# A change to a kernel

A Trainium2 kernel in raw Bass. Each change is traced through the code before it is run; then its result is given, and at the end why.

## The inputs

From the reference program:

~~~python
D_MODEL = 1024
BATCH = 1
SEQ = 256
DEPTH = 2
DEC_BATCH = 8
DEC_SEQ = 8
PAST_LEN = 2048
PAGE_SIZE = 128
D_MIX = D_MODEL
D_A = D_MIX // 2
N_A = 64
H_A = D_A // N_A
D_B = D_MIX - D_A
H_B = 4
DK_B = D_B // H_B
R_W = 64
R_A = 64
R_G = 128
RWKV_COLS = 3 * D_A + R_W + R_A + R_G
MLSTM_COLS = 4 * D_B + 2 * H_B
IN_COLS = RWKV_COLS + MLSTM_COLS
RWKV_SPLITS = [D_A, 2 * D_A, 3 * D_A, 3 * D_A + R_W, 3 * D_A + R_W + R_A]
MLSTM_SPLITS = [2 * D_B, 3 * D_B, 4 * D_B, 4 * D_B + H_B]
CONV_W = 4
CHUNK = 64
D_FF = 2816
ALPHA = (2.0 * DEPTH) ** 0.25
BETA = (8.0 * DEPTH) ** -0.25
LN_EPS = 1e-5
GN_EPS = 64e-5
MH_EPS = 1e-6
kernel_name = 'hymba_rwkv7_mlstm_macaron_deepnorm_step'
~~~

The reference program's inputs, by name, type and shape:

~~~text
x_prompt: float32 [1, 256, 1024]
x_sample: float32 [8, 8, 1024]
state_shift: float32 [2, 8, 1792]
state_wkv: float32 [2, 8, 8, 64, 64]
state_conv: float32 [2, 8, 3, 1024]
state_C: float32 [2, 8, 4, 128, 128]
state_n: float32 [2, 8, 4, 128]
state_m: float32 [2, 8, 4]
ffn1_wg: float32 [2, 1024, 2816]
ffn1_wu: float32 [2, 1024, 2816]
ffn1_wd: float32 [2, 2816, 1024]
ln1_g: float32 [2, 1024]
ln1_b: float32 [2, 1024]
w_in: float32 [2, 1024, 3848]
mu_shift: float32 [2, 1792]
w0: float32 [2, 512]
w2: float32 [2, 64, 512]
a0: float32 [2, 512]
a2: float32 [2, 64, 512]
g2: float32 [2, 128, 512]
k_k: float32 [2, 512]
k_a: float32 [2, 512]
r_k: float32 [2, 8, 64]
gn_g: float32 [2, 512]
gn_b: float32 [2, 512]
conv_w: float32 [2, 4, 1024]
conv_b: float32 [2, 1024]
i_bias: float32 [2, 4]
f_bias: float32 [2, 4]
mh_g: float32 [2, 512]
w_out: float32 [2, 1024, 1024]
ln2_g: float32 [2, 1024]
ln2_b: float32 [2, 1024]
ffn2_wg: float32 [2, 1024, 2816]
ffn2_wu: float32 [2, 1024, 2816]
ffn2_wd: float32 [2, 2816, 1024]
ln3_g: float32 [2, 1024]
ln3_b: float32 [2, 1024]
~~~

## The kernel

This version passes the check below. Parts that the changes do not touch are left out, as marked.

~~~python
import math
from contextlib import ExitStack
import concourse.bass as bass
from concourse import mybir
ALU = mybir.AluOpType
ACT = mybir.ActivationFunctionType
F32 = mybir.dt.float32
F32R = mybir.dt.float32r
AX_X = mybir.AxisListType.X
P = 128
NEG = -1e30
E_HALF = math.exp(-0.5)
class Signal:
    def __init__(self, sem, n, head=0):
        self.sem, self.n, self.head = sem, n, head
    def by(self, L, k):
        return L * self.n + (self.head + k)
def hymba_kernel(nc, I, O):
    DEPTH, DM, FF = I["ffn1_wg"].shape
    TP = I["x_prompt"].shape[1]
    SB, ST, _ = I["x_sample"].shape
    TS = SB * ST
    T = TP + TS
    HA, NA = I["state_wkv"].shape[2:4]
    HB, DK = I["state_C"].shape[2:4]
# ... lines 26 to 35 left out
    NPC = TP // CH
    NCH = NPC + 1
    NJ = DA // P
    NRW = 3 * NJ + 2
    NQK = 2 * DB // P
# ... lines 41 to 44 left out
    SEG = LEAD + ST
    S0C = LEAD + TP
    W = S0C + SB * SEG
    NTT = 3
    TT = [(0, P), (P, P), (2 * P, TS)]
    assert T == 320 and TP == 2 * P and NA == CH == TS and 2 * NA == P == DK and RW == CH and KT == 8 and ST == 8
# ... lines 51 to 61 left out
    MT = (*(("v", h) for h in range(HB)), ("o", 0), ("o", 1), *(("qk", n) for n in range(NQK)), ("o", 2), ("o", 3))
    MCOL = {"qk": 0, "v": NQK, "o": NQK + HB}
# ... lines 64 to 66 left out
    with ExitStack() as ctx:
# ... lines 68 to 75 left out
        ring = sb("ring", [P, 2 * RS * KT * P])
# ... lines 77 to 83 left out
        spare = sb("spare", [P, 2 * KT * T])
# ... lines 85 to 97 left out
        segneg = sb("segneg", [HB, TS])
# ... lines 99 to 116 left out
        scratch = sb("scratch", [P, SCW])
        OPEN = 2 * NFF * T
        def area(at, *dims, rows=P, of=scratch):
            n = math.prod(dims)
            assert at + n <= of.shape[1], (at, dims)
            v = of[0:rows, at:at + n]
            if len(dims) == 1:
                return v
            names = " ".join(f"d{i}" for i in range(len(dims)))
            return v.rearrange(f"p ({names}) -> p {names}", **{f"d{i}": d for i, d in enumerate(dims)})
# ... lines 127 to 138 left out
        xrows = area(OPEN, NTT, DM)
        last_rows = area(0, 2, DM, of=spare)
        token_var, token_sd, token_root, token_shift = (area(17408 + 8 * i, NTT) for i in range(4))
        token_parts = area(17440, NTT, 2, 6)
        token_stats = area(17480, NTT, 2)
        zflat = z[:, :, :].rearrange("p a b -> p (a b)")
        gatew = area(OPEN + 2 * P, KT, CH // 2)
        gate_parts = area(0, T, of=zflat)
# ... lines 147 to 153 left out
        cols = area(3952, NTT, 5, HB)
# ... lines 155 to 169 left out
        qk = area(12744, NQK, T)
# ... lines 171 to 173 left out
        e2 = area(4 * T, NJ, T, of=zflat)
        pq_wide = area(16584, NQK - 1, W)
        pq_last = area(0, 1, W, of=zflat)
        pq = [pq_wide[:, n, :] for n in range(NQK - 1)] + [pq_last[:, 0, :]]
        NCQ = 3
        cq = [area((1 + i) * W, W, of=zflat) for i in range(NCQ)]
        scores = area(21064, NCH, NJ, 2, 2, CH)
        uv = area(16584, NCH, NJ, 2, CH)
        bkh = area(0, NJ, NCH, 2, CH, of=spare)
        ati = area(2560, NCH, NJ, CH, of=spare)
        t1 = area(2560 + NCH * NJ * CH, NCH, NJ, CH, of=spare)
# ... lines 185 to 193 left out
        sdec = area(9736, NJ, NA)
        rsb = area(9992, NJ, NA)
        ysq = area(10248, NJ, NA)
        rsb_s = area(20168, NJ, NA)
        ctail = area(9224, 2, P, rows=5 * END_BLOCK)
# ... lines 199 to 204 stand in the diff
        wkv_rows = area(6144, SB, NJ // 2, P, of=ring)
        C0 = raw[:, :, :].rearrange("p h (b e) -> p h b e", b=SB)
        OWN = SB // 2 * ST
        qm = area(15304, HB, SB * (OWN + ST))
# ... lines 209 to 215 stand in the diff
        def by_head(t):
            return [t[..., q * NA:(q + 1) * NA] for q in range(2)]
        bktm = [by_head(area(2560, SB, P, of=spare)), [area(20424, SB, NA), area(4314, SB, NA)],
                by_head(area(0, SB, P, of=spare)), by_head(area(15304, SB, P))]
        wkv_out = area(5384, SB, NJ, NA)
# ... lines 221 to 223 left out
        bank = [ctx.enter_context(nc.psum_tensor(f"bank{i}", [P, 512], F32)) for i in range(8)]
# ... lines 225 to 230 left out
        rows_in = [signal(f"rows_in{n}", 0, 16) for n in range(NTT)]
# ... lines 232 to 288 left out
        cols_turned = signal("cols_turned", 1)
        cols_ready = signal("cols_ready", 1)
        kv_turned = signal("kv_turned", 2 * NTT)
        kv_ready = signal("kv_ready", 2 * NTT)
        og_ready = signal("og_ready", 1)
        tile_mm = signal("tile_mm", NTT)
        wlog_ready = signal("wlog_ready", NTT)
        wexp_ready = signal("wexp_ready", NTT)
        tile_w = signal("tile_w", NTT)
        num_mm = signal("num_mm", NTT)
        num_ready = signal("num_ready", NTT)
        caug_ready = signal("caug_ready", 2)
# ... lines 301 to 305 left out
        hmean_ready = signal("hmean_ready", 2)
        hsq_ready = signal("hsq_ready", 2)
        hvar_ready = signal("hvar_ready", 2)
        hsd_ready = signal("hsd_ready", 2)
        h_ready = signal("h_ready", 2)
        vmask_ready = signal("vmask_ready", HB // 2)
        left_mm = signal("left_mm", 13)
        left_done = signal("left_done", 13)
# ... lines 314 to 319 left out
        NLV = [6] * NPC + [3]
        NSTEP = sum(NLV)
        t1_mm = signal("t1_mm", NSTEP - NCH)
        t1_ready = signal("t1_ready", NSTEP)
        x_mm = signal("x_mm", NSTEP)
        x_copied = signal("x_copied", NSTEP)
        side_mm = signal("side_mm", 19)
        side_copied = signal("side_copied", 19 - (NCH + 1) // 2)
# ... lines 328 to 364 left out
        y_out = signal("y_out", 0, 32 * NTT)
# ... lines 366 to 369 left out
        def seqs(ap):
            s = ap.shape
            names = " ".join(f"q{i}" for i in range(len(s) - 1))
            return ap.rearrange(f"{names} (b t) -> {names} b t", t=ST)
# ... lines 374 to 390 left out
        def heads4(b, at=0):
# ... lines 392 to 435 left out
        def gate_columns(pe, L):
# ... lines 437 to 440 left out
            for n in range(NTT):
# ... lines 442 to 446 left out
            for h in range(0, HB, 2):
                own = (2 * 5 + 1) * HB + h
                last = pe.matmul(bank[4][PART[1], own:own + 1], row[:, 2, 2 * P:T], sel[:, h + 1, 0:1],
                                 start=True, stop=True)
            last.then_inc(cols_turned.sem, 1)
        def keys_of_tile(pe, L, n):
# ... lines 453 to 456 left out
            for h in range(HB):
                last = turn(pe, bank[4 + n][0:rows, h * DK:(h + 1) * DK], qk[:, HB + h, at:at + rows])
                if n == 2 and h % 2 == 0:
                    last = turn(pe, bank[4 + n][PART[1], h * DK:(h + 1) * DK], qk[:, HB + h + 1, at:at + rows])
# ... lines 461 to 471 left out
            last.then_inc(kv_turned.sem, 1)
        def tile_scores(pe, L, n):
            at, rows, _ = tile_views(n)
            if n == 0:
# ... lines 476 to 483 stand in the diff
                        pe.transpose(bank[b][:, h * rows:(h + 1) * rows],
                                     cols[0:rows, n, i, h:h + 1].broadcast_to([rows, P]), ident[0:rows, 0:rows])
            for h in range(HB):
# ... lines 487 to 492 stand in the diff
        def add_of(h):
            b, at = (6, h) if h < 3 else (5, 1)
            return bank[b][:, at * (DK + 1):(at + 1) * (DK + 1)]
        def tile_values(pe, L, n):
# ... lines 497 to 503 stand in the diff
                    pe.matmul(num_of(h, rows), qh[:, h, 0:rows], Caug[:, h, :], start=False, stop=True)
            for h in range(HB):
                last = pe.matmul(add_of(h), kt[0:rows, n, h, :], va[0:rows, n, h, :], start=True, stop=True)
            last.then_inc(num_mm.sem, 1)
        def samples_at(h):
            return slice(h // 2 * (DK + 1), h // 2 * (DK + 1) + DK)
# ... lines 510 to 516 stand in the diff
                last.then_inc(inter_mm.sem, 1)
            pe.wait_ge(qm_ready.sem, qm_ready.by(L, h + 2))
            for b in range(SB // 2):
                for q in range(2):
                    for half in range(2):
                        at = half * (SB // 2) * (OWN + ST) + b * OWN
                        pe.matmul(bank[4][(2 * q + half) * OWN:(2 * q + half + 1) * OWN, samples_at(h)],
                                  qm[:, h + q, at:at + OWN], C0[:, h + q, half * (SB // 2) + b, :],
                                  start=(b == 0), stop=False, skip_group_check=True)
            for q, part in enumerate(PART):
                last = pe.matmul(bank[4][part, h // 2 * (DK + 1):(h // 2 + 1) * (DK + 1)], wexp[0:TS, h + q, 0:TS],
# ... lines 528 to 541 stand in the diff
            if kind == "C":
                g, half, q = i // 4, i // 2 % 2, i % 2
                pe.wait_ge(vmask_ready.sem, vmask_ready.by(L, g + 1))
# ... lines 545 to 551 stand in the diff
            elif kind == "N":
                for h in range(HB):
                    last = pe.matmul(b[:, h * SB:(h + 1) * SB], kt[0:TS, 2, h, :], bmask[0:TS, :],
                                     start=True, stop=True)
            else:
                pe.wait_ge(left_done.sem, left_done.by(L, u))
                last = turn(pe, b[0:HB + SB * HB, 0:P], nout[:, :])
# ... lines 559 to 565 stand in the diff
            return k - (NCH + 1) // 2 if k >= KEYS else 1 + max(0, k - VALUES) // 2
        def side_bank(k):
            return bank[5] if VALUES <= k < KEYS and (k - VALUES) % 2 else bank[7]
        def side(pe, L, k):
            if k == 0:
                pe.wait_ge(kv_ready.sem, kv_ready.by(L, 4))
            elif VALUES + 2 <= k <= KEYS and (k - VALUES) % 2 == 0:
                pe.wait_ge(tokens_copied.sem, tokens_copied.by(L, (k - VALUES) // 2))
            elif k == KEYS:
                pe.wait_ge(tokens_copied.sem, tokens_copied.by(L, (NCH + 1) // 2))
            elif k == VALUES + 1:
                pe.wait_ge(kv_ready.sem, kv_ready.by(L, 2 * NTT))
            else:
                pe.wait_ge(side_copied.sem, side_copied.by(L, copied_by_scalar(k)))
# ... lines 580 to 582 left out
            elif k < KEYS:
# ... lines 584 to 589 left out
            elif k < RVS:
                if k == KEYS:
                    pe.wait_ge(bkh_ready.sem, bkh_ready.by(L, 1))
                for j in range(NJ):
                    last = pe.transpose(b[:, j * P:(j + 1) * P],
                                        bkh[:, j, k - KEYS, :, :].rearrange("p s t -> p (s t)"), ident[:, :])
            elif k < ENDS:
                for n, c in enumerate(RV[k - RVS]):
# ... lines 598 to 629 left out
        def product(pe, L, n):
            lv, c = LEVELS[n]
            pe.wait_ge(x_copied.sem, x_copied.by(L, max(LEVELS.index((lv - 1, c)) + 1, NCH - 1)))
# ... lines 633 to 674 left out
        def samples_memory_products(pe, L, j):
            if j == 0:
                pe.wait_ge(side_copied.sem, side_copied.by(L, copied_by_scalar(NSIDE)))
            sums = bank[3][:, :].rearrange("p (j s t) -> p j s t", j=NJ, s=2)
            for b in range(SB):
                for q, part in enumerate(PART):
                    last = pe.matmul(sums[part, j, :, b * ST:(b + 1) * ST], s0[part, b, j, :],
                                     ar[part, j, NPC, :, b * ST:(b + 1) * ST], start=True, stop=True)
# ... lines 683 to 707 left out
        def samples_memory_after(pe, L, i):
            j = MEMORIES[i]
            if i == 0:
                pe.wait_ge(left_done.sem, left_done.by(L, NLEFT))
# ... lines 712 to 720 left out
        def recurrence(pe, L):
            for c in range(NPC):
                if c == 0:
                    pe.wait_ge(x_copied.sem, x_copied.by(L, NSTEP))
                    pe.wait_ge(side_copied.sem, side_copied.by(L, copied_by_scalar(ENDS)))
# ... lines 726 to 791 left out
        def tensor_mixers(pe, L):
# ... lines 793 to 803 left out
            tile_scores(pe, L, 0)
            pe.wait_ge(score_ready.sem, score_ready.by(L, 2 * NCH))
            for n in range(NSTEP):
# ... lines 807 to 810 left out
                    if n > NCH:
                        grow(pe, L, n - 1)
                if n in SIDE_AT:
                    side(pe, L, SIDE_AT.index(n))
# ... lines 815 to 821 stand in the diff
                    if LEFT_AT[u] == n:
# ... lines 823 to 832 stand in the diff
            if t == 0:
                act.wait_ge(vec_ready.sem, vec_ready.by(L, 1))
            b, mu = bank[t % RS], vec[:, V_MU + n:V_MU + n + 1]
            act.activation(tails[:, :, n], b[:, TP - 1:T:ST], ACT.Copy)
            act.activation(rm[:, n, 1:TP], b[:, 0:TP - 1], ACT.Identity, scale=mu)
            act.activation(seqs(rm[:, n, TP:T])[:, :, 1:ST], seqs(b[:, TP:T])[:, :, 0:ST - 1], ACT.Identity,
                           scale=mu).then_inc(prev_ready.sem, 1)
        def mlstm_tile_out(act, L, t):
# ... lines 841 to 847 left out
            else:
                act.activation(pq[n][:, LEAD:S0C], b[:, 0:TP], ACT.Copy)
                act.activation(hist(pq[n])[:, :, LEAD:SEG], seqs(b[:, TP:T]), ACT.Copy)
                last = act.activation(ends[:, :, :, n], b[:, TP - ST:T].rearrange("p (s t) -> p s t", t=ST)[
                    :, :, ST - LEAD:ST], ACT.Copy)
            last.then_inc(out_ready.sem, 1)
        def silu_of(act, L, n):
            act.wait_ge(conv_ready.sem, conv_ready.by(L, n + 1))
            c = cq[n % NCQ]
            act.activation(qk[:, n, 0:TP], c[:, 0:TP], ACT.Silu)
            act.activation(seqs(qk[:, n, TP:T]), hist(c)[:, :, 0:ST], ACT.Silu).then_inc(qk_ready.sem, 1)
# ... lines 859 to 877 left out
        def first_exponents(act, L):
            act.preload_act_table_set("natural_log_exp_and_others")
            act.wait_ge(absf_ready.sem, absf_ready.by(L, 1))
            act.activation(row[:, 2, :], row[:, 2, :], ACT.Exp, scale=-1.0)
            act.wait_ge(cum_ready.sem, cum_ready.by(L, 1))
            act.activation(e1[:, :, :], cum[:, :, :], ACT.Exp, scale=-E_HALF).then_inc(exp_ready.sem, 1)
        def logarithms(act, L):
# ... lines 885 to 889 left out
            act.activation(kksq[:, :, :], kksq[:, :, :], ACT.Exp, scale=-0.5).then_inc(kk_norm.sem, 1)
        def second_exponents(act, L):
            act.wait_ge(cumx_ready.sem, cumx_ready.by(L, 1))
            act.activation(e2[:, :, :], e2[:, :, :], ACT.Exp, scale=-E_HALF).then_inc(exp_ready.sem, 1)
            act.activation(lw[:, :, :], cum[:, :, :], ACT.Exp, scale=E_HALF).then_inc(exp_ready.sem, 1)
        def copy_gate_columns(act, L):
            act.wait_ge(cols_turned.sem, cols_turned.by(L, 1))
            act.activation(n0[:, :, :], bank[4][:, 64:64 + SB * HB].rearrange("p (b h) -> p b h", b=SB), ACT.Copy)
            for n in range(NTT):
# ... lines 899 to 901 left out
                act.activation(cols[0:rows, n, 0:2, :], src[:, 0:2, :], ACT.Exp)
                act.activation(cols[0:rows, n, 2:kept, :], src[:, 2:kept, :], ACT.Copy)
            own = (2 * 5 + 1) * HB
            last = act.activation(cols[PART[1], 2, 1, 0:HB:2], bank[4][PART[1], own:own + HB:2], ACT.Exp)
# ... lines 906 to 917 left out
        def copy_values(act, L, n):
            rows = TT[n][1]
            act.wait_ge(kv_turned.sem, kv_turned.by(L, NTT + n + 1))
# ... lines 921 to 930 left out
        def output_gains(act, L, first, last):
            for h in range(first, last):
                gained = act.activation(og[:, h, :], og[:, h, :], ACT.Identity, scale=vec[:, V_MH + h:V_MH + h + 1])
            if last == HB:
# ... lines 935 to 948 stand in the diff
                        "p (h d) -> p h d", h=2), ACT.Copy)
                last.then_inc(num_ready.sem, 1)
                return
            act.activation(num[0:rows, n, 0:3, :], bank[4][0:rows, 0:3 * (DK + 1)].rearrange("p (h d) -> p h d", h=3),
                           ACT.Copy)
# ... lines 954 to 966 stand in the diff
                hsd_ready.sem, 1)
        def copy_side(act, L, k):
            act.wait_ge(side_mm.sem, side_mm.by(L, k + 1))
            b = side_bank(k)
            if k < VALUES:
                last = act.activation(tail[:, :], b[0:(SB + 1) * NRW, 0:P], ACT.Copy)
            elif k < KEYS:
# ... lines 974 to 976 left out
            elif k < RVS:
                last = act.activation(bkt[k - KEYS][:, :, :, :].rearrange("p j q n -> p (j q n)"), b[:, :], ACT.Copy)
            elif k < ENDS:
                chunks_ = RV[k - RVS]
                last = act.activation(yr[:, slot(chunks_[0]):slot(chunks_[-1]) + 1, :, :].rearrange(
                    "p c j v -> p (c j v)"), b[:, 0:len(chunks_) * NJ * NA], ACT.Copy)
            elif k < MEMS:
                for i, (s0_, s1_) in enumerate(END_ROWS):
                    rows = slice(0, (s1_ - s0_) * END_BLOCK)
# ... lines 986 to 991 stand in the diff
        def copy_growth(act, L, n):
            lv, c = LEVELS[n]
            act.wait_ge(x_mm.sem, x_mm.by(L, n + 1))
            for q in range(2):
# ... lines 996 to 1015 left out
        def scalar_recurrence(act, L, split_hi):
            for c in range(NPC):
# ... lines 1018 to 1034 left out
                if c == 0:
                    act.wait_ge(left_done.sem, left_done.by(L, NLEFT))
# ... lines 1037 to 1055 left out
        def scalar_mixers(act, L, split_hi):
            act.drain()
            output_gains(act, L, 0, 2)
            for n in range(NTT):
                copy_keys(act, L, n)
            for n in range(NTT):
                copy_values(act, L, n)
                if n == 0:
                    output_gains(act, L, 2, HB)
            act.preload_act_table_set("natural_log_exp_and_others")
            for n in range(NSTEP):
                if n < NCH:
                    copy_growth(act, L, n)
# ... lines 1069 to 1090 stand in the diff
            return t.rearrange("p j (c t) -> p j c t", t=CH)
        def col(at, j):
            return vec[:, at + j:at + j + 1]
        def level_mask(lv):
            return bcast(lvmask[:, lv, :].rearrange("p (o t) -> p o t", o=1), 1, NJ)
        def presets(dve, L):
# ... lines 1097 to 1100 left out
            dve.tensor_tensor(rm[:, :, TP:T:ST], bank[6][:, 0:NRW * SB].rearrange("p (b n) -> p n b", b=SB),
# ... lines 1102 to 1120 left out
        def gate_sums(dve, L):
# ... lines 1122 to 1132 left out
            dve.tensor_copy(row[:, 2, TP:T], g_[:, TP:T])
            dve.drain()
            tt(lim[:, 0:1], b_[:, P - 1:P], m_[:, P - 1:P], ALU.add)
            tt(row[:, 2, TP:T:ST], g_[:, TP:T:ST], lim[:, 8:8 + SB], ALU.max)
            dve.drain()
            dve.tensor_tensor_scan(m_[:, P:TP], ones[0:HB, :], g_[:, P:TP], lim[:, 0:1], ALU.mult, ALU.max)
            dve.tensor_tensor_scan(m_[:, TP:T], segneg[:, :], row[:, 2, TP:T], 0.0, ALU.add, ALU.max)
            dve.drain()
            tt(lim[:, 1:2], b_[:, TP - 1:TP], m_[:, TP - 1:TP], ALU.add)
            tt(lim[:, 16:16 + SB], b_[:, TP + ST - 1:T:ST], m_[:, TP + ST - 1:T:ST], ALU.add)
            ts(row[:, 5, :], m_, -1.0, None, ALU.mult)
            ts(row[:, 6, P:TP], m_[:, P:TP], -1.0, lim[:, 0:1], ALU.mult, ALU.add)
            per_seq = lambda ap: bcast(ap.rearrange("h (b t) -> h b t", t=1), 2, ST)
            tt(seqs(row[:, 6, TP:T]), per_seq(lim[:, 8:8 + SB]), seqs(m_[:, TP:T]), ALU.subtract)
# ... lines 1147 to 1149 left out
            stt(out=seqs(row[:, 2, TP:T]), in0=seqs(g_[:, TP:T]), scalar=LOG_KSCALE,
                in1=per_seq(m_[:, TP + ST - 1:T:ST]), op0=ALU.add, op1=ALU.subtract).then_inc(rows_ready.sem, 1)
# ... lines 1152 to 1174 left out
        def decayed_queries(dve, L):
            dve.wait_ge(exp_ready.sem, exp_ready.by(L, 1))
            dve.tensor_tensor(ar[:, :, :, 1, :], chunks(rm[:, 0:NJ, :]), chunks(e1[:, :, :]), ALU.mult)
            dve.tensor_copy(dlast[:, :, 0:NPC], e1[:, :, CH - 1:TP:CH])
            dve.tensor_copy(dlast[:, :, NPC:NPC + SB], e1[:, :, TP + ST - 1:T:ST]).then_inc(dlast_ready.sem, 1)
# ... lines 1180 to 1214 left out
        def conv(dve, L, n):
# ... lines 1216 to 1222 left out
                if j:
                    dve.drain()
                    last = dve.scalar_tensor_tensor(out=out, in0=src, scalar=w, in1=out, op0=ALU.mult, op1=ALU.add)
                else:
                    dve.tensor_scalar(out, src, w, vec[:, V_CB + n:V_CB + n + 1], ALU.mult, ALU.add)
# ... lines 1228 to 1234 stand in the diff
                                                op0=ALU.add, op1=ALU.add)
# ... lines 1236 to 1249 stand in the diff
            if n == 2:
                dve.wait_ge(qm_zero.sem, qm_zero.by(L, 1))
# ... lines 1252 to 1258 stand in the diff
                else:
                    last = dve.scalar_tensor_tensor(out=Caug[:, h, :], in0=Caug[:, h, :],
                                                    scalar=rexp[:, h * P + P - 1:h * P + P], in1=add_of(h),
                                                    op0=ALU.mult, op1=ALU.add)
            last.then_inc(caug_ready.sem, 1)
        def inter_sums(dve, L):
            dve.wait_ge(inter_mm.sem, inter_mm.by(L, 1))
            sel_b = bcast(bmask[0:TS, :].rearrange("p (o b) -> p o b", o=1), 1, HB)
            dve.tensor_tensor(inter[0:TS, 0:HB * SB].rearrange("p (h b) -> p h b", h=HB),
                              bank[6][0:TS, 0:HB * SB].rearrange("p (h b) -> p h b", h=HB), sel_b,
                              ALU.mult).then_inc(inter_read.sem, 1)
            dve.drain()
            dve.tensor_reduce(inter[0:TS, 32:36], inter[0:TS, 0:HB * SB].rearrange("p (h b) -> p h b", h=HB), AX_X,
                              ALU.add)
        def head_views(g):
            rows, at, tiles = ((P, 0, slice(0, 2)), (TS, 48, slice(2, 3)))[g]
            n = HB * (2 - g)
            stat = lambda i: small[0:rows, at + 8 * i:at + 8 * i + n]
            heads = num[0:rows, tiles, :, :].rearrange("p n h d -> p (n h) d")
            wide = lambda s: bcast(s.rearrange("p (h o) -> p h o", o=1), 2, DK)
            return rows, tiles, n, stat, heads, wide
# ... lines 1280 to 1286 stand in the diff
            den = heads[:, :, DK]
            stt(out=stat(0), in0=den, scalar=-1.0, in1=den, op0=ALU.mult, op1=ALU.max)
            dve.tensor_reduce(stat(1), heads[:, :, 0:DK], AX_X, ALU.add)
            dve.drain()
            by_tile = stat(0).rearrange("p (n h) -> p n h", h=HB)
            tt(by_tile, by_tile, cols[0:rows, tiles, 0, :], ALU.max)
            ts(stat(1), stat(1), 1.0 / DK, None, ALU.mult)
            dve.drain()
            dve.reciprocal(stat(0), stat(0))
            tt(heads[:, :, 0:DK], heads[:, :, 0:DK], wide(stat(1)), ALU.subtract).then_inc(hmean_ready.sem, 1)
            dve.drain()
        def head_spreads(dve, L, g):
# ... lines 1299 to 1305 stand in the diff
            dve.drain()
            tt(stat(2), stat(2), stat(0), ALU.mult)
            dve.drain()
# ... lines 1309 to 1315 stand in the diff
            dve.drain()
            dve.tensor_tensor(heads[:, :, 0:DK], heads[:, :, 0:DK], wide(stat(3)), ALU.mult).then_inc(h_ready.sem, 1)
        def left_over_done(dve, L, u):
            kind, i = LEFT[u]
            b = bank[4 + u % 3]
            dve.wait_ge(left_mm.sem, left_mm.by(L, u + 1))
            if kind == "C":
                h, half = 2 * (i // 4) + i % 2, i // 2 % 2
# ... lines 1324 to 1341 stand in the diff
            else:
                last = dve.tensor_copy(nrow[:, :], b[0:HB + SB * HB, 0:P])
            last.then_inc(left_done.sem, 1)
        def mix_lo(dve, L, j):
# ... lines 1346 to 1439 left out
        def vector_mixers(dve, L, split_lo):
# ... lines 1441 to 1454 left out
                    tt(t1[:, c - 1, :, :], ati[:, c - 1, :, :], level_mask(0), ALU.mult).then_inc(t1_ready.sem, 1)
            tile_logs(dve, L, 0)
            for c in range(0, NCH - 1, 2):
                copy_tokens(dve, L, c)
# ... lines 1459 to 1471 stand in the diff
                    own_queries(dve, L, 2)
                    own_queries(dve, L, 3)
# ... lines 1474 to 1496 stand in the diff
            pool.affine_select(out=ident[:, :], in_=ident[:, :], compare_op=ALU.not_equal, fill=1.0, base=0,
                               pattern=[[-1, P]], channel_multiplier=1)
            pool.drain()
            pool.nop().then_inc(ident_ready.sem, 1)
        def make_constants(pool):
# ... lines 1502 to 1518 left out
            for q in range(2):
# ... lines 1520 to 1533 left out
                sel_(out=bm, in_=bm, compare_op=ALU.is_ge, fill=0.0, base=0, pattern=[[-ST, SB]],
                     channel_multiplier=1)
            for q in range(2):
                part = slice(q * CH, (q + 1) * CH)
                bm = bmask[part, :]
                sel_(out=bm, in_=bm, compare_op=ALU.is_ge, fill=0.0, base=ST - 1, pattern=[[ST, SB]],
                     channel_multiplier=-1)
                for incl in range(2):
                    m = seqs(scmask[part, 1, incl, :])
                    sel_(out=m, in_=m, compare_op=ALU.is_ge, fill=0.0, base=0, pattern=[[-ST, SB], [0, ST]],
# ... lines 1544 to 1552 left out
            m = negmask[0:TS, 1, 0:TS]
            sel_(out=m, in_=m, compare_op=ALU.is_ge, fill=NEG, base=0, pattern=[[1, TS]], channel_multiplier=-1)
# ... lines 1555 to 1558 left out
            ms(keep64[:, 0:TP:CH], 0.0)
            ms(keep64[:, TP:T:ST], 0.0)
            ms(keep128[:, 0:TP:P], 0.0)
            ms(keep128[:, TP:T:ST], 0.0)
            ms(segneg[:, 0:TS:ST], NEG)
# ... lines 1564 to 1570 left out
            m = seqs(negmask[0:TS, 1, 0:TS])
            sel_(out=m, in_=m, compare_op=ALU.is_ge, fill=NEG, base=0, pattern=[[-ST, SB], [0, ST]],
# ... lines 1573 to 1618 left out
        def masked_values(pool, L, g):
            values = va[:, 2, 2 * g, 0:DK].rearrange("t (o e) -> t o e", o=1)
            own = bmask[:, :].rearrange("t (b o) -> t b o", o=1)
            pool.tensor_tensor(vmask[g], bcast(values, 1, SB), bcast(own, 2, DK),
                               ALU.mult).then_inc(vmask_ready.sem, 1)
        def memory_term(pool, L, j):
            own = bcast(bmask[:, :].rearrange("p (b o) -> p b o", o=1), 2, NA)
            for q in range(2):
                src = bcast(bkt[NPC][:, j, q:q + 1, :], 1, SB)
                last = pool.tensor_tensor(bktm[j][q], src, own, ALU.mult)
            last.then_inc(memory_terms.sem, 1)
        def pool_mixers(pool, L):
# ... lines 1631 to 1651 left out
            for s in range(2):
# ... lines 1653 to 1657 left out
                                   ALU.mult)
                for q, part in enumerate(PART):
                    last = pool.tensor_tensor(
                        seqs(bkh[part, :, NPC, s, :]), seqs(bk[part, :, NPC, s ^ q, :]),
                        bcast(dlast[part, :, NPC:NPC + SB].rearrange("p j (c o) -> p j c o", o=1), 3, ST), ALU.mult)
# ... lines 1663 to 1668 stand in the diff
            carry(pool)
            for a, part in enumerate(PART):
                for q in range(2):
# ... lines 1672 to 1694 stand in the diff
            pool.wait_ge(left_done.sem, left_done.by(L, NLEFT))
            carry(pool)
            dma(lay(O["p_C"]).rearrange("l b h d e -> d (l b h) e"), Caug[:, :, 0:DK]).then_inc(n_out.sem, 16)
            dma(lay(O["p_n"]).rearrange("l b h d -> (l b h) d"), nrow[0:HB, :]).then_inc(n_out.sem, 16)
            dma(lay(O["s_n"]).rearrange("l b h d -> (l b h) d"), nrow[HB:HB + SB * HB, :]).then_inc(n_out.sem, 16)
# ... lines 1700 to 1741 left out
        def _(sp):
# ... lines 1743 to 1746 left out
            for L in range(DEPTH):
# ... lines 1748 to 1781 left out
                for h in range(HB):
                    sp.dma_start(C0[:, h, :, :], lay(I["state_C"])[:, :, h, :, :].rearrange(
                        "l b d e -> d (l b) e")).then_inc(c0_in.sem, 16)
                sp.wait_ge(side_copied.sem, side_copied.by(L, VALUES))
# ... lines 1786 to 1789 left out
                sp.wait_ge(side_copied.sem, side_copied.by(L, copied_by_scalar(MEMS)))
# ... lines 1791 to 1795 left out
                for h in range(HB):
                    sp.wait_ge(left_done.sem, left_done.by(L, LEFT.index(("C", 4 * (h // 2) + 2 + h % 2)) + 1))
                    sp.dma_start(lay(O["s_C"])[:, :, h, :, :].rearrange("l b d e -> d (l b) e"),
                                 C0[:, h, :, :]).then_inc(c_out.sem, 16)
# ... lines 1800 to 1802 left out
            for c, (n, half) in enumerate(END_TILES):
# ... lines 1804 to 1807 left out
                rows = slice(0, P) if n < 2 else slice(P - TS, P)
                sp.dma_start(out, xrows[rows, n, cols_]).then_inc(y_out.sem, 16)
            sp.wait_ge(y_out.sem, 16 * 2 * NTT)
# ... lines 1811 to 1816 left out
        def _(pe):
            pe.wait_ge(ident_ready.sem, 1)
            for n, (at, rows) in enumerate(TT):
                pe.wait_ge(rows_in[n].sem, 16)
                for k in range(KT):
                    mm = pe.transpose(bank[k][:, at:at + rows], xrows[0:rows, n, k * P:(k + 1) * P],
                                      ident[0:rows, 0:rows])
                    if n == NTT - 1:
# ... lines 1825 to 1831 left out
            for L in range(DEPTH):
# ... lines 1833 to 1929 left out
                def ffn(base, f, which):
# ... lines 1931 to 1984 left out
                    for n, (k0, rows, o0, _) in enumerate(LAST_DOWN):
                        pe.wait_ge(lo_ready.sem, lo_ready.by(L, first + NDN + n + 1))
                        if n == NDN - 1:
# ... lines 1988 to 1990 left out
                            elif L == DEPTH - 1:
                                pe.wait_ge(z_ready.sem, ALL_Z - 2)
                                for c in range(NTT):
                                    turned(c, 0, range(4))
                                for c in range(NTT):
# ... lines 1996 to 2053 left out
            for c in range(NTT):
                turned(c, 1, range(2, 4))
        @block.scalar
        def _(act):
            act.wait_ge(ident_ready.sem, 1)
            act.activation(early, ident[0:1, 0:1], ACT.Copy)
            for L in range(DEPTH):
# ... lines 2061 to 2078 left out
                def root_of_variance(which, rstd):
# ... lines 2080 to 2085 left out
                    act.activation(rstd, rstd, ACT.Exp, scale=-0.5).then_inc(rstd_ready.sem, 1)
# ... lines 2087 to 2230 left out
            for n, half in END_TILES:
                act.wait_ge(end_turned.sem, NTT * half + n + 1)
# ... lines 2233 to 2235 left out
        def _(dve):
            dve.nop().then_inc(up_done.sem, 2)
            dve.nop().then_inc(hl_done.sem, 2)
            def token_halves(half):
                for c in range(NTT):
                    dve.wait_ge(end_turned.sem, NTT * half + c + 1)
# ... lines 2242 to 2460 left out
            for n in range(NTT):
# ... lines 2462 to 2543 left out
~~~

## The check

Each version is built for the chip and then run in the instruction-level simulator with its race detector on. The run must end, and the outputs must be finite and agree with the reference within bounds. A version can fail by a data race, a semaphore race, a deadlock, NaN or inf, wrong values, a read of memory that it has not written, or a refusal by the build. The simulator fills memory that was never written with NaN and refuses most reads of bytes that still belong to an earlier tile.

## Change 1, to the kernel above

~~~diff
--- before.py
+++ after.py
@@ -199,6 +199,7 @@
         kt = area(0, NTT, HB, DK, of=ring)
         va = area(1536, NTT, HB, DK + 1, of=ring)
         rexp = area(3084, HB * P, of=ring)
+        rexp_s = area(5656, HB * TS, of=ring)
         wexp = area(3596, HB, P, of=ring)
         num = area(4108, NTT, HB, DK + 1, of=ring)
         tail = area(6144, P, rows=(SB + 1) * NRW, of=ring)
@@ -209,7 +210,7 @@
         qh = area(20424, HB, P)
         inter = area(27720, 36)
         hsq = area(0, 2 * HB * DK, of=spare)
-        vmask = [area(1536, SB, DK, of=spare), area(15304, SB, DK)]
+        vmask = [area(9480, SB, DK), area(15304, SB, DK)]
         s0 = area(12744, SB, NJ, NA)
         s0sum = area(14792, NJ, 2, TS)
         decay = area(10504, SB, NJ, NA)
@@ -476,8 +477,10 @@
                 pe.wait_ge(kv_ready.sem, kv_ready.by(L, 5))
                 pe.wait_ge(cols_ready.sem, cols_ready.by(L, 1))
             else:
-                pe.wait_ge(num_ready.sem, num_ready.by(L, n))
-                pe.wait_ge(caug_ready.sem, caug_ready.by(L, n))
+                pe.wait_ge(num_ready.sem, num_ready.by(L, TURN[n]))
+                pe.wait_ge(caug_ready.sem, caug_ready.by(L, 1))
+                if n == 1:
+                    pe.wait_ge(left_done.sem, left_done.by(L, 2 * HB))
             for i, b in ((3, 4), (4, 5)):
                 if n or i == 3:
                     for h in range(HB):
@@ -487,6 +490,7 @@
                 last = pe.matmul(bank[6][0:rows, h * rows:(h + 1) * rows], qk[:, HB + h, at:at + rows],
                                  qk[:, h, at:at + rows], start=True, stop=True)
             last.then_inc(tile_mm.sem, 1)
+        TURN = (0, 2, 1)
         def num_of(h, rows):
             b, at = (4, h) if h < 3 else (5, 0)
             return bank[b][0:rows, at * (DK + 1):(at + 1) * (DK + 1)]
@@ -497,7 +501,7 @@
             at, rows, _ = tile_views(n)
             if n == 0:
                 pe.wait_ge(side_copied.sem, side_copied.by(L, copied_by_scalar(KEYS)))
-            pe.wait_ge(tile_w.sem, tile_w.by(L, n + 1))
+            pe.wait_ge(tile_w.sem, tile_w.by(L, TURN[n] + 1))
             for h in range(HB):
                 pe.matmul(num_of(h, rows), wexp[0:rows, h, 0:rows], va[0:rows, n, h, :], start=True, stop=(n == 0))
                 if n == 1:
@@ -510,7 +514,7 @@
         def samples_of_heads(pe, L, h):
             if h == 0:
                 pe.wait_ge(c0_in.sem, c0_in.by(L, 64))
-                pe.wait_ge(tile_w.sem, tile_w.by(L, NTT))
+                pe.wait_ge(tile_w.sem, tile_w.by(L, TURN[2] + 1))
                 for g in range(HB):
                     last = pe.matmul(bank[6][0:TS, g * SB:(g + 1) * SB], qh[:, g, 0:TS], n0[:, :, g],
                                      start=True, stop=True)
@@ -528,14 +532,13 @@
                                  va[0:TS, 2, h + q, :], start=False, stop=True, skip_group_check=True)
             if h + 2 == HB:
                 last.then_inc(num_mm.sem, 1)
-        LEFT = (("C", 0), ("C", 1), ("C", 2), ("C", 3), ("H", 0), ("H", 1), ("C", 4), ("C", 5), ("C", 6), ("C", 7),
-                ("H", 2), ("N", 0), ("T", 0))
+        LEFT = (*(("C", i) for i in range(2 * HB)), ("H", 2), ("H", 0), ("H", 1), ("N", 0), ("T", 0))
         NLEFT = len(LEFT)
         def left_over(pe, L, u):
             kind, i = LEFT[u]
             b = bank[4 + u % 3]
             if u == 0:
-                pe.wait_ge(num_ready.sem, num_ready.by(L, NTT))
+                pe.wait_ge(num_ready.sem, num_ready.by(L, TURN[2] + 1))
                 pe.wait_ge(inter_read.sem, inter_read.by(L, 1))
             if u >= 3:
                 pe.wait_ge(left_done.sem, left_done.by(L, u - 2))
@@ -545,7 +548,9 @@
                 last = pe.matmul(b[:, :], kt[PART[q], 2, 2 * g, :], vmask[g][PART[q], 4 * half:4 * half + 4, :],
                                  start=True, stop=True)
             elif kind == "H":
-                pe.wait_ge(h_ready.sem, h_ready.by(L, 1 if i < 2 else 2))
+                pe.wait_ge(h_ready.sem, h_ready.by(L, 2 if i < 2 else 1))
+                if i == 2:
+                    pe.wait_ge(caug_ready.sem, caug_ready.by(L, 2))
                 rows = TT[i][1]
                 for h in range(HB):
                     last = turn(pe, b[:, h * rows:(h + 1) * rows], num[0:rows, i, h, 0:DK])
@@ -559,7 +564,7 @@
             last.then_inc(left_mm.sem, 1)
         VALUES, KEYS, RVS, ENDS, MEMS = 1, 1 + NCH, 1 + 2 * NCH, 4 + 2 * NCH, 5 + 2 * NCH
         NSIDE = MEMS + SB // 2
-        SIDE_AT = [*range(KEYS), 9, 10, 11, 13, 14, 15, 16, 17, 19, 20, 21, 23, 24]
+        SIDE_AT = [*range(KEYS), 9, 10, 11, 13, 14, 15, 16, 17, 19, 21, 22, 23, 24]
         assert len(SIDE_AT) == NSIDE
         RV = ((0, 1), (2, 3), (NPC,))
         def copied_by_scalar(k):
@@ -815,7 +820,7 @@
                 if n in NUM_AT:
                     tile_values(pe, L, NUM_AT.index(n))
                 if n in SCORES_AT:
-                    tile_scores(pe, L, 1 + SCORES_AT.index(n))
+                    tile_scores(pe, L, TURN[1 + SCORES_AT.index(n)])
                 if n in HEAD_AT:
                     samples_of_heads(pe, L, 2 * HEAD_AT.index(n))
                 for u in range(NLEFT):
@@ -823,10 +828,10 @@
                         left_over(pe, L, u)
             grow(pe, L, NSTEP - 1)
             recurrence(pe, L)
-        NUM_AT = (7, 12)
-        SCORES_AT = (9, 14)
-        HEAD_AT = (17, 18)
-        LEFT_AT = (20, 20, 21, 21, 22, 22, 23, 23, 24, 24, 25, 26, NSTEP)
+        NUM_AT = (7, 21)
+        SCORES_AT = (9, 18)
+        HEAD_AT = (12, 13)
+        LEFT_AT = (14, 14, 15, 15, 16, 16, 17, 17, 23, 25, 25, 26, NSTEP)
         def rwkv_tile_previous(act, L, t):
             n = RT[t]
             act.wait_ge(used.sem, used.by(L, WI + t + 1))
@@ -935,14 +940,14 @@
                 gained.then_inc(og_ready.sem, 1)
         def tile_weights(act, L, n):
             rows = TT[n][1]
-            act.wait_ge(tile_mm.sem, tile_mm.by(L, n + 1))
+            act.wait_ge(tile_mm.sem, tile_mm.by(L, TURN[n] + 1))
             if n:
-                act.activation(rexp[:, 0:HB * rows], bank[5][:, 0:HB * rows], ACT.Exp)
-            act.wait_ge(wlog_ready.sem, wlog_ready.by(L, n + 1))
+                act.activation((rexp if n == 1 else rexp_s)[:, 0:HB * rows], bank[5][:, 0:HB * rows], ACT.Exp)
+            act.wait_ge(wlog_ready.sem, wlog_ready.by(L, TURN[n] + 1))
             act.activation(wexp[0:rows, :, 0:rows], wexp[0:rows, :, 0:rows], ACT.Exp).then_inc(wexp_ready.sem, 1)
         def copy_nums(act, L, n):
             rows = TT[n][1]
-            act.wait_ge(num_mm.sem, num_mm.by(L, n + 1))
+            act.wait_ge(num_mm.sem, num_mm.by(L, TURN[n] + 1))
             if n == 2:
                 for q, part in enumerate(PART):
                     last = act.activation(num[0:TS, n, q:HB:2, :], bank[4][part, 0:2 * (DK + 1)].rearrange(
@@ -954,13 +959,13 @@
             act.activation(num[0:rows, n, 3, :], bank[5][0:rows, 0:DK + 1], ACT.Copy).then_inc(num_ready.sem, 1)
         def head_squares(act, L, g):
             rows, tiles, n, stat, heads, wide = head_views(g)
-            act.wait_ge(hmean_ready.sem, hmean_ready.by(L, g + 1))
-            if g == 0:
+            act.wait_ge(hmean_ready.sem, hmean_ready.by(L, 2 - g))
+            if g:
                 act.wait_ge(side_copied.sem, side_copied.by(L, copied_by_scalar(RVS)))
             act.activation(hsq[0:rows, 0:n * DK].rearrange("p (h d) -> p h d", d=DK), heads[:, :, 0:DK],
                            ACT.Square).then_inc(hsq_ready.sem, 1)
         def head_roots(act, L, g):
-            act.wait_ge(hvar_ready.sem, hvar_ready.by(L, g + 1))
+            act.wait_ge(hvar_ready.sem, hvar_ready.by(L, 2 - g))
             rows, at = ((P, 0), (TS, 48))[g]
             n = HB * (2 - g)
             act.activation(small[0:rows, at + 24:at + 24 + n], small[0:rows, at + 16:at + 16 + n], ACT.Sqrt).then_inc(
@@ -986,6 +991,8 @@
                     last = act.activation(ctail[rows, i, :], b[rows, i * P:(i + 1) * P], ACT.Copy)
             else:
                 i = k - MEMS
+                if i == 0:
+                    act.wait_ge(tile_w.sem, tile_w.by(L, NTT))
                 last = act.activation(s0[:, 2 * i:2 * i + 2, :, :].rearrange("p b j v -> p (b j v)"), b[:, :],
                                       ACT.Copy)
             last.then_inc(side_copied.sem, 1)
@@ -1069,22 +1076,22 @@
                 if n in SIDE_AT and SIDE_AT.index(n) not in range(VALUES, KEYS, 2):
                     copy_side(act, L, SIDE_AT.index(n))
                 if n in WEIGHTS_AT:
-                    tile_weights(act, L, WEIGHTS_AT.index(n))
+                    tile_weights(act, L, TURN[WEIGHTS_AT.index(n)])
                 if n >= NCH:
                     copy_growth(act, L, n)
                 if n in NUMS_OUT_AT:
-                    copy_nums(act, L, NUMS_OUT_AT.index(n))
+                    copy_nums(act, L, TURN[NUMS_OUT_AT.index(n)])
                 if n in SQUARES_AT:
-                    head_squares(act, L, SQUARES_AT.index(n))
-                if n == SQUARES_AT[0] + 1:
+                    head_squares(act, L, 1 - SQUARES_AT.index(n))
+                if n == WEIGHTS_AT[2] + 1:
                     act.preload_act_table_set("sqrt_and_others")
                 if n in ROOTS_AT:
-                    head_roots(act, L, ROOTS_AT.index(n))
+                    head_roots(act, L, 1 - ROOTS_AT.index(n))
             scalar_recurrence(act, L, split_hi)
-        WEIGHTS_AT = (4, 9, 14)
-        NUMS_OUT_AT = (7, 12, 19)
-        SQUARES_AT = (17, 20)
-        ROOTS_AT = (19, 22)
+        WEIGHTS_AT = (4, 9, 18)
+        NUMS_OUT_AT = (7, 13, 21)
+        SQUARES_AT = (15, 22)
+        ROOTS_AT = (20, 23)
         def flat(t):
             return t.rearrange("p j t -> p (j t)")
         def chunks(t):
@@ -1228,7 +1235,7 @@
             last.then_inc(conv_ready.sem, 1)
         def tile_logs(dve, L, n):
             rows, kind = tile_views(n)[1:]
-            dve.wait_ge(tile_mm.sem, tile_mm.by(L, n + 1))
+            dve.wait_ge(tile_mm.sem, tile_mm.by(L, TURN[n] + 1))
             for h in range(HB):
                 last = dve.scalar_tensor_tensor(out=wexp[0:rows, h, 0:rows], in0=bank[4][0:rows, h * rows:(h + 1) * rows],
                                                 scalar=cols[0:rows, n, 2, h:h + 1], in1=negmask[0:rows, kind, 0:rows],
@@ -1236,14 +1243,15 @@
             last.then_inc(wlog_ready.sem, 1)
         def own_queries(dve, L, h):
             own = qm[:, h, :].rearrange("p (b s) -> p b s", b=SB)[:, :, 0:ST]
-            dve.tensor_tensor(own, seqs(qk[:, h, TP:T]), seqs(rexp[:, h * TS:(h + 1) * TS]),
+            dve.tensor_tensor(own, seqs(qk[:, h, TP:T]), seqs(rexp_s[:, h * TS:(h + 1) * TS]),
                               ALU.mult).then_inc(qm_ready.sem, 1)
         def tile_products(dve, L, n):
             at, rows, _ = tile_views(n)
-            dve.wait_ge(wexp_ready.sem, wexp_ready.by(L, n + 1))
+            dve.wait_ge(wexp_ready.sem, wexp_ready.by(L, TURN[n] + 1))
             if n:
                 dve.tensor_tensor(qh[:, :, 0:rows], qk[:, 0:HB, at:at + rows],
-                                  rexp[:, 0:HB * rows].rearrange("p (h t) -> p h t", h=HB), ALU.mult)
+                                  (rexp if n == 1 else rexp_s)[:, 0:HB * rows].rearrange("p (h t) -> p h t", h=HB),
+                                  ALU.mult)
             dve.scalar_tensor_tensor(
                 out=wexp[0:rows, :, 0:rows], in0=bank[6][0:rows, 0:HB * rows].rearrange("p (h t) -> p h t", h=HB),
                 scalar=KSCALE, in1=wexp[0:rows, :, 0:rows], op0=ALU.mult, op1=ALU.mult).then_inc(tile_w.sem, 1)
@@ -1252,7 +1260,7 @@
                 own_queries(dve, L, 0)
                 own_queries(dve, L, 1)
         def memory_added(dve, L, n):
-            dve.wait_ge(num_ready.sem, num_ready.by(L, n + 1))
+            dve.wait_ge(num_ready.sem, num_ready.by(L, TURN[n] + 1))
             for h in range(HB):
                 if n == 0:
                     last = dve.tensor_copy(Caug[:, h, :], add_of(h))
@@ -1280,7 +1288,7 @@
         def head_means(dve, L, g):
             rows, tiles, n, stat, heads, wide = head_views(g)
             tt, stt, ts = dve.tensor_tensor, dve.scalar_tensor_tensor, dve.tensor_scalar
-            dve.wait_ge(num_ready.sem, num_ready.by(L, 2 + g))
+            dve.wait_ge(num_ready.sem, num_ready.by(L, NTT - g))
             if g:
                 tt(num[0:TS, 2, :, DK], num[0:TS, 2, :, DK], inter[0:TS, 32:36], ALU.add)
                 dve.drain()
@@ -1299,7 +1307,7 @@
             rows, tiles, n, stat, heads, wide = head_views(g)
             tt, stt = dve.tensor_tensor, dve.scalar_tensor_tensor
             squares_ = hsq[0:rows, 0:n * DK].rearrange("p (h d) -> p h d", d=DK)
-            dve.wait_ge(hsq_ready.sem, hsq_ready.by(L, g + 1))
+            dve.wait_ge(hsq_ready.sem, hsq_ready.by(L, 2 - g))
             dve.tensor_reduce(stat(2), squares_, AX_X, ALU.add)
             dve.drain()
             stt(out=stat(2), in0=stat(2), scalar=1.0 / DK, in1=stat(0), op0=ALU.mult, op1=ALU.mult)
@@ -1309,7 +1317,7 @@
             dve.tensor_scalar(stat(2), stat(2), MH_EPS, None, ALU.add).then_inc(hvar_ready.sem, 1)
         def head_scaled(dve, L, g):
             rows, tiles, n, stat, heads, wide = head_views(g)
-            dve.wait_ge(hsd_ready.sem, hsd_ready.by(L, g + 1))
+            dve.wait_ge(hsd_ready.sem, hsd_ready.by(L, 2 - g))
             dve.reciprocal(stat(3), stat(3))
             dve.drain()
             dve.tensor_tensor(stat(3), stat(3), stat(0), ALU.mult)
@@ -1324,18 +1332,18 @@
                 for k in range(4):
                     s = 4 * half + k
                     at = h * TS + s * ST + ST - 1
-                    last = dve.scalar_tensor_tensor(out=C0[:, h, s, :], in0=C0[:, h, s, :], scalar=rexp[:, at:at + 1],
+                    last = dve.scalar_tensor_tensor(out=C0[:, h, s, :], in0=C0[:, h, s, :], scalar=rexp_s[:, at:at + 1],
                                                     in1=b[:, k * DK:(k + 1) * DK], op0=ALU.mult, op1=ALU.add)
             elif kind == "H":
                 at, rows = TT[i]
-                if i == 0:
+                if i == 2:
                     dve.wait_ge(og_ready.sem, og_ready.by(L, 1))
                 last = dve.tensor_tensor(og[:, :, at:at + rows], b[:, 0:HB * rows].rearrange("p (h t) -> p h t", h=HB),
                                          og[:, :, at:at + rows], ALU.mult)
             elif kind == "N":
                 dve.tensor_copy(nout[:, 0:HB], Caug[:, :, DK])
                 nb = nout[:, HB:HB + SB * HB].rearrange("p (b h) -> p b h", b=SB)
-                dec = rexp[:, 0:HB * TS].rearrange("p (h b t) -> p b h t", h=HB, t=ST)[:, :, :, ST - 1]
+                dec = rexp_s[:, 0:HB * TS].rearrange("p (h b t) -> p b h t", h=HB, t=ST)[:, :, :, ST - 1]
                 dve.tensor_tensor(nb, n0[:, :, :], dec, ALU.mult)
                 dve.drain()
                 last = dve.tensor_tensor(nb, nb, b[:, 0:HB * SB].rearrange("p (h b) -> p b h", h=HB), ALU.add)
@@ -1459,13 +1467,13 @@
             for n in range(NCH, NSTEP):
                 lv, c = LEVELS[n]
                 if n in LOGS_AT:
-                    tile_logs(dve, L, 1 + LOGS_AT.index(n))
+                    tile_logs(dve, L, TURN[1 + LOGS_AT.index(n)])
                 dve.wait_ge(t1_mm.sem, t1_mm.by(L, n - NCH + 1))
                 tt(t1[:, c, :, :], heads4(bank[n % 2]), level_mask(lv), ALU.mult).then_inc(t1_ready.sem, 1)
                 if n == NCH:
                     copy_tokens(dve, L, NCH - 1)
                 if n in PRODUCTS_AT:
-                    tile_products(dve, L, PRODUCTS_AT.index(n))
+                    tile_products(dve, L, TURN[PRODUCTS_AT.index(n)])
                 if n in ADDED_AT:
                     memory_added(dve, L, ADDED_AT.index(n))
                 if n == QUERIES_AT:
@@ -1474,23 +1482,23 @@
                 if n == INTER_AT:
                     inter_sums(dve, L)
                 if n in MEANS_AT:
-                    head_means(dve, L, MEANS_AT.index(n))
+                    head_means(dve, L, 1 - MEANS_AT.index(n))
                 if n in SPREADS_AT:
-                    head_spreads(dve, L, SPREADS_AT.index(n))
+                    head_spreads(dve, L, 1 - SPREADS_AT.index(n))
                 if n in SCALED_AT:
-                    head_scaled(dve, L, SCALED_AT.index(n))
+                    head_scaled(dve, L, 1 - SCALED_AT.index(n))
                 for u in range(NLEFT):
                     if LEFT_AT[u] == n:
                         left_over_done(dve, L, u)
             vector_recurrence(dve, L, split_lo)
-        LOGS_AT = (10, 15)
-        PRODUCTS_AT = (6, 11, 16)
-        ADDED_AT = (8, 13)
-        QUERIES_AT = 17
-        INTER_AT = 17
-        MEANS_AT = (17, 20)
-        SPREADS_AT = (19, 21)
-        SCALED_AT = (20, 23)
+        LOGS_AT = (10, 19)
+        PRODUCTS_AT = (6, 11, 20)
+        ADDED_AT = (8, 22)
+        QUERIES_AT = 12
+        INTER_AT = 13
+        MEANS_AT = (15, 22)
+        SPREADS_AT = (16, 23)
+        SCALED_AT = (21, 24)
         def make_identity(pool):
             pool.memset(ident[:, :], 0.0)
             pool.drain()
@@ -1663,6 +1671,7 @@
             last.then_inc(bkh_ready.sem, 1)
             pool.drain()
             pool.wait_ge(kv_ready.sem, kv_ready.by(L, 2 * NTT))
+            masked_values(pool, L, 0)
             pool.memset(qm[:, :, :], 0.0).then_inc(qm_zero.sem, 1)
             pool.drain()
             pool.wait_ge(tail_out.sem, tail_out.by(L, 32))
@@ -1672,23 +1681,20 @@
                     src = lay(I["state_wkv"]).rearrange("l b (j h) v k -> v (l b j) h k", h=4)
                     dma(wkv_rows[part, :, :, q * NA:(q + 1) * NA].rearrange("p b j k -> p (b j) k"),
                         src[:, :, 2 * a + q, :]).then_inc(wkv_in.sem, 16)
-            pool.wait_ge(tile_mm.sem, tile_mm.by(L, NTT))
+            pool.wait_ge(cols_turned.sem, cols_turned.by(L, 1))
             for j in range(NJ):
                 pool.tensor_tensor(decay[:, :, j, :], bcast(id64[:, :].rearrange("p (o t) -> p o t", o=1), 1, SB),
                                    bcast(dlast[:, j, NPC:NPC + SB].rearrange("p (b o) -> p b o", o=1), 2, NA),
                                    ALU.mult)
             pool.drain()
-            pool.wait_ge(side_copied.sem, side_copied.by(L, copied_by_scalar(RVS)))
-            masked_values(pool, L, 0)
-            pool.wait_ge(num_mm.sem, num_mm.by(L, NTT))
+            pool.wait_ge(num_mm.sem, num_mm.by(L, TURN[2] + 1))
             masked_values(pool, L, 1)
             pool.drain()
             pool.wait_ge(side_copied.sem, side_copied.by(L, copied_by_scalar(MEMS)))
-            pool.wait_ge(hvar_ready.sem, hvar_ready.by(L, 1))
+            pool.wait_ge(hvar_ready.sem, hvar_ready.by(L, 2))
             memory_term(pool, L, 1)
-            pool.wait_ge(left_mm.sem, left_mm.by(L, 10))
+            pool.wait_ge(left_mm.sem, left_mm.by(L, 2 * HB))
             memory_term(pool, L, 3)
-            pool.wait_ge(hvar_ready.sem, hvar_ready.by(L, 2))
             memory_term(pool, L, 2)
             pool.wait_ge(x_copied.sem, x_copied.by(L, NSTEP))
             memory_term(pool, L, 0)
~~~

### Trace

1. Hunks in order.
- `rexp_s` is new, at ring 5656. `vmask[0]` moves from spare 1536 to scratch 9480.
- `TURN = (0, 2, 1)`: tile 2 (samples) becomes the second tile for `tile_mm`, `wlog_ready`, `wexp_ready`, `tile_w`, `num_mm` and `num_ready`. `tile_scores` (banks 4, 5, 6) gains a `left_done` 8 wait for tile 1.
- `LEFT` becomes eight C, H2, H0, H1, N, T. The H waits swap and H2 also waits `caug_ready` 2.
- `SIDE_AT` and the `*_AT` tables move.
- Scalar: `rexp_s` for tile 2, swapped head groups, the `hsq` guard on g=1, a `tile_w` wait before `s0`, and a later table preload.
- Vector: the same reordering, with sample decays read from `rexp_s`.
- Pool: `masked_values(0)` moves early, `decay` waits `cols_turned`, and the `hvar_ready` waits move.

2. Sizes. `num` holds 3·4·129 = 1548 words, so it ends at 4108+1548 = 5656. `rexp_s` is 4·64 = 256, ending at 5912, below `tail` and `wkv_rows` at 6144. Scratch `vmask[0]` is 8·128 = 1024, 9480 to 10504. `ctail` is 9224 to 9480 and `decay` starts at 10504. The printed overlaps are `sdec`, `rsb` and `ysq`, recurrence buffers by name.

3. Counts. NCH=5, NSTEP=27, VALUES=1, KEYS=6, RVS=11, ENDS=14, MEMS=15, NSIDE=19. `SIDE_AT` has 6+13 = 19 entries. `LEFT` has 8+3+2 = 13, as has `LEFT_AT`, and `left_mm` is built for 13. `TURN` is a closure name bound before the mixer calls.

4. First exchange. PE n=9 runs `tile_scores(2)` after `num_ready` 1 and `caug_ready` 1, so Scalar and Vector have emptied tile 0's banks 4, 5, 6. Vector logs tile 2 at 10 and Scalar's exponent wait (n=9) needs `wlog_ready` 2. Could that cycle? Vector 10 does the logs before its `t1_mm` wait, and Vector 9 needs only the PE 9 product, issued ahead of the scores. It progresses.

5. Samples. Vector 11 waits `wexp_ready` 2, writes `qh`, bumps `tile_w` to 2, waits `qm_zero`, then issues queries 0 and 1. Queries 2 and 3 follow at 12. PE 12 needs `tile_w` 2 and `qm_ready` 2; PE 13 needs `qm_ready` 4. Bank 6 was read by the products before `tile_w` 2, and bank 4 by the logs. PE 13 gives `num_mm` 2 and Scalar 13 gives `num_ready` 2. That copy follows `copy_growth(13)`, which needs `grow(13)` at PE 14; there `grow` precedes the left-overs, so the `num_ready` wait in u=0 can be met.

6. Left-overs C. u=0..7 fall at 14 to 17 in banks 4,5,6,4,5,6,4,5. From u=3 each waits `left_done` u−2, which frees its own bank. C0 updates follow `num_ready` 2, so PE's sample reads of C0 are complete. `vmask[1]` shares 15304 with `qm`; Pool waits `num_mm` `TURN[2] + 1` = 2, incremented by the last sample matmul. TensorE matmuls complete in program order, so the `qm` reads are over.

7. Tile 1. PE 18 waits `left_done` 8, so banks 4, 5, 6 are empty. Vector 19 overwrites `wexp` after `tile_mm` 3, a later matmul than those reading tile 2's `wexp`. Vector 20 overwrites `qh`; its last reader signalled `inter_mm`, waited for by `inter_sums` at 13. Scalar 18 writes `rexp` while the sample decays stay in `rexp_s`. Its `wlog_ready` wait is met at the top of Vector 19.

8. Does the added `tile_w` 3 wait on Scalar 21 lock? It needs Vector 20, which needs `wexp_ready` 3 (Scalar 18) and the PE 20 product (`x_copied` 17, Scalar 16). Neither needs Scalar 21. The wait is required: `s0` (12744 to 14792) covers `qk` (12744 to 15304), last read by tile 1. The entry of `SIDE_AT` at index MEMS is 21, so the guard sits at the first `s0` write.

9. PE 21 puts tile 1 values in banks 4, 5, 6 after `tile_w` 3. Scalar 21 copies the `num_of` parts in banks 4 and 5 after `copy_growth(21)`, which needs PE 22's `grow(21)`, fed by Vector 21. Vector 21 also does `head_scaled` for g=1, needing Scalar 20's root. `num_ready` 3 then releases Vector 22: `memory_added(1)`, `caug_ready` 2, and means g=0. Scalar squares at 22, Vector spreads at 23, Scalar roots at 23, Vector scales at 24. PE reaches 23 and 24 without waiting for those, so no cycle appears.

10. Late left-overs. u=8 (H2) uses bank 6 at 23. Its `left_done` 6 wait does not cover `memory_added` reading bank 6, but the added `caug_ready` 2 wait does. u=9 (H0) uses bank 4, ordered after Scalar's copy through `h_ready` 2. u=10 (H1) uses bank 5; add 3 there was read before `caug_ready` 2. u=11 uses bank 6 after `left_done` 9. `og_ready` is now waited for at i=2, the first H.

11. Head scratch. `hsq` (spare 0 to 1024) lies over `bkh`. g=1 is first and has the `copied_by_scalar(RVS)` = 8 wait, met by Scalar 14. g=0 rewrites `hsq` after `hmean_ready` 2, issued by Vector at 22, past the reduce and drain at 16. `small` uses columns from 0 and from 48, disjoint. The inter sums (13) precede means g=1 (15). The last Exp is at 18, the sqrt preload at 19, the first Sqrt at 20. Square at 15 and 22 is a cheap function; the Trainium skill's ScalarE page says each set carries such functions as filler.

12. Pool. Is `bktm[1]` at 20424 safe over `qh`, now read at PE 21? `hvar_ready` 2 implies `num_ready` 3, hence those reads ended. `bktm[2]` at spare 0 follows the same count, past both `hsq` reads. `bktm[3]` at 15304 follows `left_mm` 8, all C reads of `vmask[1]`. Swapping `decay` and `masked_values(0)` could break a consumer keyed to `vmask_ready` 1, but PE waited `vmask_ready` 2 at 16, and Pool drains after `decay` before that increment. The first MEMS side step is at 21.

13. `decay` and `vmask[0]` are now written earlier. The printed row users end at `gate_columns`, whose last matmul raises `cols_turned`. `vmask[0]` is written after Pool's own `bkh` work and `kv_ready` 6. The earlier tenants of 9480 to 12552, and SP's waits before loading C0, stand in lines left out; no printed line shows a live reader.

14. Weighing. No wait count is unreachable and no printed overlap is unordered. The riskiest printed access is H2 into bank 6 against Vector's `add_of` read, closed by `pe.wait_ge(caug_ready.sem, caug_ready.by(L, 2))`; next is `s0` over `qk`, closed by the `tile_w` wait. The unseen tenants of 9480 leave some chance of a data race. The forecast is a pass.

Verdict before the run: it passes the check (chance of passing: 80 in 100).

### Result

The version failed with a data race.

~~~text
RaceCondition: Single-core race (core 0)
READ(scratch) without proper synchronization with prior op WRITE(scratch) which is DVE instruction #342, but this READ is only synchronized with DVE instructions through #341.
Prior Instruction I-12160 : DVE TensorReduce out=[dt.float32@scratch_set+27752:[[27760, 64], [1, 4]]] in=[dt.float32@scratch_set+27720:[[27760, 64], [8, 4], [1, 8]]] op=AluOpType.add axis=AxisListType.X 
Current Instruction I-12176 : DVE TensorTensor wait:S[num_ready]>=2 out=[dt.float32@ring_set+5268:[[8192, 64], [129, 4]]] in=[dt.float32@ring_set+5268:[[8192, 64], [129, 4]], dt.float32@scratch_set+27752:[[27760, 64], [1, 4]]] op=AluOpType.add 
~~~

## Trying a fix

The write, DVE #342, is `inter_sums`' `tensor_reduce` into `inter[0:TS, 32:36]`: scratch 27720+32 = 27752. The read is I-12176, the first `tt` of `head_means` for g=1: its ring operand is 4108+2·516+128 = 5268, the `DK` column of tile 2. Its `num_ready` 2 wait concerns Scalar's copy and leaves Vector's own reduce unfinished, being synchronized only through #341. Formerly `head_means` for g=0 and its drains ran between the two. `MEANS_AT = (15, 22)` with `1 - MEANS_AT.index(n)` puts g=1 first, and between step 13 and step 15 no printed line drains. Step 11 checked only program order. A repair needs a drain between reduce and read. Placed before the read, it protects the sum wherever the tables put `inter_sums`. The other reordered Vector reads printed keep a drain or a semaphore chain.

~~~diff
--- before.py
+++ after.py
@@ -1291,4 +1291,5 @@
             dve.wait_ge(num_ready.sem, num_ready.by(L, NTT - g))
             if g:
+                dve.drain()
                 tt(num[0:TS, 2, :, DK], num[0:TS, 2, :, DK], inter[0:TS, 32:36], ALU.add)
                 dve.drain()
~~~

The drain stands after the reduce and before its only printed reader, so the named race closes. It adds no semaphore, count or space, and it waits only for earlier Vector work, so no new cycle arises. The remaining risk is a second fault that this one hid after step 15: the late left-overs, the moved Pool terms, or a left-out tenant of ring or scratch. The printed orderings there hold, so a pass is expected. Chance of passing: 83 in 100.

The patched version passed the check.

The patched version passed, though not on a chip, and no second fault appeared. The drain supplies the missing completion and cures the fault; it keeps the whole change. Two claims go too far. "A repair needs a drain": a semaphore wait on the reduce would also do. "wherever the tables put `inter_sums`": it must still come before g=1's add.

## Why change 1 failed

The deciding rule is the message's: queue order on DVE does not by itself order a read after a write.

Before the change, n=17 ran `inter_sums` and then `head_means` for g=0, whose drains stood before g=1 read at n=20. After it, the `t1` multiply of n=14, eight `C0` updates and the `t1` multiply of n=15 lie between.

The Trainium skill's VectorE page measured stale reads between consecutive DVE operations and reports that one intervening operation removes them. Ten intervene here, so those measurements do not show that a chip would read a stale sum, but they do not make queue order a guarantee either; this kernel was not run on a chip.

The trace in hindsight. Step 11 passed over the fault: "The inter sums (13) precede means g=1 (15)." It took program order on Vector for completion. The printed code shows what was missing: `inter_sums` drains before the reduce but not after it; the C branch of `left_over_done` prints only a `left_mm` wait and the updates; and `head_means` drained only after its add when `if g:` held.

Step 14's claim that "no printed overlap is unordered" is therefore false. These counts hold on recount: `side_copied` 8 for RVS in step 11, `x_copied` 17 in step 8, provided that `LEVELS`, which stands in lines left out, runs level by level, and the 13 left-overs in step 3. The doubt in step 13 about earlier tenants of 9480 is not what the message reports; the patched version keeps that placement and passes.

To carry over. When stages on the Vector queue are reordered, list for each same-engine write and later read the drain or semaphore wait between them in the new order, since a drain inside a stage that used to run between may have been their only ordering.
